# A change to a kernel

A Trainium2 kernel in raw Bass. Each change is traced through the code before it is run; then its result is given, and at the end why.

## The inputs

From the reference program:

~~~python
D_MODEL = 1024
BATCH = 1
SEQ = 1024
DEPTH = 1
DEC_BATCH = 8
DEC_SEQ = 1
PAST_LEN = 512
PAGE_SIZE = 128
N_META = 16
N_HEADS = 16
N_KV_HEADS = 4
HEAD_DIM = 64
ATTN_WIDTH = N_HEADS * HEAD_DIM
IDX_HEADS = 4
IDX_DIM = 64
TOP_K_MAX = 256
Q_BLOCK = 128
D_INNER = 2 * D_MODEL
SSD_HEAD_DIM = 64
SSD_HEADS = D_INNER // SSD_HEAD_DIM
SSD_GROUPS = 4
HEADS_PER_GROUP = SSD_HEADS // SSD_GROUPS
D_STATE = 128
CONV_W = 4
CONV_DIM = D_INNER + 2 * SSD_GROUPS * D_STATE
CHUNK = 128
D_FF = ((8 * D_MODEL // 3 + 127) // 128) * 128
EPS = 1e-6
IN_SPLITS = (ATTN_WIDTH, N_KV_HEADS * HEAD_DIM, N_KV_HEADS * HEAD_DIM, IDX_HEADS * IDX_DIM, IDX_DIM, IDX_HEADS,
             D_INNER, CONV_DIM, SSD_HEADS, D_MODEL, D_MODEL)
IN_COLS = sum(IN_SPLITS)
kernel_name = "hybrid_dsa_ssd_macaron_step"
~~~

The reference program's inputs, by name, type and shape:

~~~text
x_prompt: float32 [1, 1024, 1024]
x_sample: float32 [8, 1, 1024]
cache_k: float32 [1, 40, 128, 4, 64]
cache_v: float32 [1, 40, 128, 4, 64]
cache_kidx: float32 [1, 40, 128, 64]
state_ssm: float32 [1, 8, 32, 64, 128]
state_conv: float32 [1, 8, 3, 3072]
page_table: int32 [8, 4]
meta_tokens: float32 [16, 1024]
g_ffn1: float32 [1, 1024]
w_ffn1_gate: float32 [1, 1024, 2816]
w_ffn1_up: float32 [1, 1024, 2816]
w_ffn1_down: float32 [1, 2816, 1024]
g_mix: float32 [1, 1024]
w_in: float32 [1, 1024, 9060]
g_q: float32 [1, 64]
g_k: float32 [1, 64]
conv_w: float32 [1, 4, 3072]
conv_b: float32 [1, 3072]
dt_bias: float32 [1, 32]
a_log: float32 [1, 32]
d_skip: float32 [1, 32]
g_ssd_norm: float32 [1, 2048]
w_attn_out: float32 [1, 1024, 1024]
w_ssd_out: float32 [1, 2048, 1024]
w_o: float32 [1, 1024, 1024]
g_ffn2: float32 [1, 1024]
w_ffn2_gate: float32 [1, 1024, 2816]
w_ffn2_up: float32 [1, 1024, 2816]
w_ffn2_down: float32 [1, 2816, 1024]
~~~

## The kernel

This version passes the check below. Parts that the changes do not touch are left out, as marked.

~~~python
import functools
from contextlib import ExitStack
import concourse.bass as bass
from concourse import mybir
ALU = mybir.AluOpType
ACT = mybir.ActivationFunctionType
F32 = mybir.dt.float32
F32R = mybir.dt.float32r
BF16 = mybir.dt.bfloat16
I32 = mybir.dt.int32
U32 = mybir.dt.uint32
AX_X = mybir.AxisListType.X
P = 128
D = 1024
KD = D // P
META, SEQ, NS = 16, 1024, 8
L = META + SEQ
T = L + NS
# ... lines 19 to 21 left out
HD, NH, NKV = 64, 16, 4
TOPK = min(256, L // 4)
PAGES, PS = 4, 128
PAST = PAGES * PS
TOPK_S = min(256, (PAST + 1) // 4)
DI, DSTATE, SH, SG = 2048, 128, 32, 4
# ... lines 28 to 48 left out
class Chain:
    def __init__(self, eng, sem):
        self.eng, self.sem, self.n = eng, sem, 0
    def step(self, ins):
        ins.then_inc(self.sem, 1)
        self.n = self.n + 1
        return ins
    def run(self, ins):
        self.step(ins)
        self.settle()
    def settle(self):
        self.eng.wait_ge(self.sem, self.n)
def build(nc, A, O):
    ctx = ExitStack()
    with ctx:
        ctx.enter_context(nc.allow_non_contiguous_dma(reason="small parameter vectors"))
        def sem(name):
            return ctx.enter_context(nc.semaphore(name))
        BASE = 16512
        top = {}
        def at(name, shape, dt=F32, off=0):
            return nc.alloc_sbuf_tensor_at(name, shape, dt, offset=off)
# ... lines 71 to 73 left out
            def take(self, name, shape, dt=F32):
                n = 1
                for s in shape[1:]:
                    n *= s
                n = (n * (2 if dt == BF16 else 4) + 31) // 32 * 32
                t = at(name, shape, dt, self.cur)
                self.cur += n
                assert self.cur <= self.end, (name, self.cur - self.end)
                return t
        XB = KD * T * 4
# ... lines 84 to 86 left out
        R1 = r.cur
        X = r.take("X", [P, KD, T])
        wraw = r.take("wraw", [P, 2, 1024])
        WHI = r.cur
        whi = r.take("whi", [P, 2, 1024], F32R)
        wlo = r.take("wlo", [P, 2, 1024], F32R)
        ident = r.take("ident", [P, P])
# ... lines 94 to 96 left out
        delta8 = r.take("delta8", [P, NS, NS])
        hm = r.take("hm", [P, 2])
        rep = r.take("rep", [NS, P])
# ... lines 100 to 113 left out
        qis = r.take("qis", [P, 2, NS])
        kxs = r.take("kxs", [P, NS])
        kis = r.take("kis", [NS, 68])
        ksam = r.take("ksam", [NS, 256])
        vsam = r.take("vsam", [NS, 256])
# ... lines 119 to 122 left out
        hf = at("hf", [P, KD, T], F32, BASE + XB)
# ... lines 124 to 134 left out
        qT = at("qT", [P, KD, T], F32, R1)
# ... lines 136 to 172 left out
        SMP = a.cur
# ... lines 174 to 180 left out
        kout = at("kout", [P, NT, 256], F32, KOUT)
# ... lines 182 to 184 left out
        mb8 = a.take("mb8", [P, L], BF16)
# ... lines 186 to 188 left out
        NXB = DI // P
        xss = a.take("xss", [P, NB, NS])
        zss = a.take("zss", [P, NXB, NS])
        ys = a.take("ys", [P, NXB, NS])
# ... lines 193 to 199 stand in the diff
        k2lo = a.take("k2lo", [P, NKV, L], F32R)
        qs = a.take("qs", [P, 2, 2, KD, P], F32R)
        kgA_off = a.cur
        kgA = a.take("kgA", [P, HALFB, 256])
        kgB = at("kgB", [P, HALFB, 256], F32, R1 + XB)
        vg = at("vg", [P, NS * PAGES, 256], F32, BASE)
# ... lines 206 to 222 stand in the diff
        dt_t = at("dt_t", [SH, T], F32, SCR + T * 4)
        dl = at("dl", [SH, T], F32, SCR + 2 * T * 4)
        de = at("de", [SH, T], F32, SCR + 3 * T * 4)
        acsT = at("acsT", [SH, T], F32, SCR + 4 * T * 4)
        NCH = 1 + SEQ // P
        ttok = at("ttok", [P, NCH, TF], F32, ki2_off)
# ... lines 229 to 239 left out
        setA = ctx.enter_context(nc.psum_tensor("setA", [P, 3, 512], F32))
        setB = ctx.enter_context(nc.psum_tensor("setB", [P, 3, 512], F32))
        bankC = ctx.enter_context(nc.psum_tensor("bankC", [P, 512], F32))
        bankD = ctx.enter_context(nc.psum_tensor("bankD", [P, 512], F32))
        SETS = [setA, setB]
        CD = [bankC, bankD]
# ... lines 246 to 278 left out
        def load_tile(sp, n, half, slot, src, first=False):
# ... lines 280 to 344 left out
        for h in range(2):
            hs = slice(h * HD, (h + 1) * HD)
# ... lines 347 to 359 left out
        def act_rows(act):
# ... lines 361 to 365 left out
            for i, (dst, _, r0, n) in enumerate(ROWS):
                act.activation(dst[:, :], setB[:, 0, r0:r0 + n], ACT.Identity).then_inc(g1_loaded if i == 0 else rows_evac, 1)
            for h in range(2):
                hs = slice(h * HD, (h + 1) * HD)
# ... lines 370 to 373 left out
        def pe_rows(pe):
            pe.wait_ge(rows_loaded, 112)
            pe.transpose(setB[:, 0, 0:NROWS], vrows[:, :], ident[0:NROWS, 0:NROWS])
            pe.transpose(setB[:, 1, 0:NTAPS], trows[:, :], ident[0:NTAPS, 0:NTAPS]).then_inc(rows_T, 1)
# ... lines 378 to 393 left out
        def act_root(act, r, c):
            w = CH[c][1]
            act.wait_ge(ss_done, 3 * r + c + 1)
            act.activation(rt[:, c, 0:w], setB[:, c, 0:w], ACT.Sqrt, bias=eps[:, 0:1], scale=1.0 / D).then_inc(rt_done, 1)
# ... lines 398 to 423 left out
        def dve_scale(v, r, c, k):
            o, w = CH[c]
            ins = v.scalar_tensor_tensor(hf[:, k, o:o + w], X[:, k, o:o + w], NORMG[r][:, k:k + 1], rs[:, c, 0:w],
# ... lines 427 to 429 left out
        def dve_low(v, r, c):
            o, w = CH[c]
            for half in range(2):
                ks = slice(4 * half, 4 * half + 4)
                v.wait_ge(hr_done, 6 * r + 2 * c + half + 1)
                ins = v.tensor_tensor(hlo[:, ks, o:o + w], hf[:, ks, o:o + w], hhi[:, ks, o:o + w].bitcast(F32), ALU.subtract)
            ins.then_inc(h_ready, 1)
        def dve_norm(v, r, ch, first=0):
# ... lines 438 to 715 left out
        def pe_in(pe):
# ... lines 717 to 734 left out
            def index_scores(slot):
                for u in range(*IDX_SLOT[slot]):
                    t, h, o = IDX_UNITS[u]
                    pe.wait_ge(*((idx_relu, u - 1) if u >= 2 else (nrt_done, NU - 1 + u)))
                    hs = slice((h % 2) * HD, (h % 2) * HD + HD)
# ... lines 740 to 762 left out
        def act_in(act):
# ... lines 764 to 792 left out
            for j, (dst, k) in enumerate(HEADS):
                rows = SH if dst is dtT else P
# ... lines 795 to 812 left out
            def index_relu(slot):
                for u in range(*IDX_SLOT[slot]):
# ... lines 815 to 819 left out
                    act.activation(relu[0:qn, u % 2, 0:n], CD[u % 2][0:qn, 0:n], ACT.Relu).then_inc(idx_relu, 1)
            for j in range(2):
                for c, (o, w) in enumerate(CH):
                    act.wait_ge(gemm_done[j], 3 * (ORD_IN + 8) + c + 1)
                    act.activation(spill2[:, j, o:o + w], SETS[j][:, c, 0:w], ACT.Silu).then_inc(gemm_evac[j], 1)
# ... lines 825 to 849 left out
            def out(b):
                j = b % 2
                act.wait_ge(conv_done, b + 1)
                act.activation(cv[:, j, 0:L], cv[:, j, 0:L], ACT.Silu).then_inc(conv_silu, 1)
                act.wait_ge(conv_silu, b + 1)
                act.dma_start(xcD[b * P:(b + 1) * P, 0:L], cv[:, j, 0:L]).then_inc(slot_out[j], 16)
# ... lines 856 to 861 left out
        def spill_tile_pair(act, dst, func, q, m, i):
            for j in range(2):
                act.wait_ge(slot_out[j], m * 16)
                for c, (o, w) in enumerate(CH):
                    act.wait_ge(gemm_done[j], q * 3 + c + 1)
                    act.activation(spill[:, j, o:o + w], SETS[j][:, c, 0:w], func).then_inc(gemm_evac[j], 1)
                act.wait_ge(gemm_evac[j], q * 3 + 3)
                act.dma_start(dst[bass.ds(i * 256 + j * P, P), :], spill[:, j, :]).then_inc(slot_out[j], 16)
        def dve_in(v, ch):
            dve_norm(v, 1, ch, 1)
            dve_dt(v, ch)
            for t in range(NT + 1):
# ... lines 874 to 878 left out
                v.tensor_copy(vd, CD[t % 2][0:w, P:3 * P]).then_inc(tok_evac, 1)
# ... lines 880 to 905 left out
            for u, (t, h, o) in enumerate(IDX_UNITS):
# ... lines 907 to 911 left out
                else:
                    v.wait_ge(idx_acc, u)
                    v.scalar_tensor_tensor(dst, relu[0:qn, u % 2, 0:n], wi9[0:qn, t, h:h + 1], dst,
                                           ALU.mult, ALU.add).then_inc(idx_acc, 1)
# ... lines 916 to 947 left out
            def conv(b):
# ... lines 949 to 951 left out
                for tap in range(1, 4):
                    if tap > 1:
                        v.wait_ge(conv_step, 2 * b + tap - 1)
                    ins = v.scalar_tensor_tensor(out, xraw[:, j, 1 + tap:1 + tap + L], cw[:, b, tap:tap + 1], out,
# ... lines 956 to 968 left out
        GW = DI // SG
        HG = SH // SG
        GB = GW // P
        over = sem("phase_over")
# ... lines 973 to 980 stand in the diff
        s_done, s_masked, exp_done, o_done, o_evac, ot_done, ot_evac = (
            sem(n) for n in ("s_done", "s_masked", "exp_done", "o_done", "o_evac", "ot_done", "ot_evac"))
        pt_done = [sem("pt_doneC"), sem("pt_doneD")]
        pt_evac = [sem("pt_evacC"), sem("pt_evacD")]
        AU = [(t, pos) for t in range(NT) for pos in range(NH if t < NT - 1 else NKV)]
        UL = (NT - 1) * NH
        QP = P // 4
        tl_done, tl_evac = sem("tail_scores"), sem("tail_scores_evac")
        def query_tile(rows, t, h):
            if t < NT - 1:
                return qs[rows, t % 2, h, :, :]
            return qs[rows, t % 2, h, 0:2, :].rearrange("p c (g q) -> p (c g) q", q=QP)[:, :, 0:LAST]
# ... lines 993 to 1005 left out
        for t, _ in AU:
            DCOUNT.append(DCOUNT[-1] + sum(b for b, *_ in groups(t)))
# ... lines 1008 to 1014 stand in the diff
        a = Region(kgA_off, R1 - kgA_off)
        sconv = [a.take(f"sconv{i}", [NS * 3, HC]) for i in range(2)]
        csT = a.take("csT", [P, NB, NS * 3])
        ctmp = a.take("ctmp", [P, NB, NS])
        tailtok = [at("tailtok0", [24, HC], F32, WHI + 8192), at("tailtok1", [24, HC], F32, vtok_off)]
        a = Region(kgA_off, R1 - kgA_off)
        hs_ = a.take("hs", [P, 2, NXB, DSTATE])
        smb = a.take("smb", [P, 2, NXB, NS])
        bx = at("bx", [P, 2, NXB, DSTATE], F32, R1 + XB)
        bcb = at("bcb", [P, 2, 2 * SG * DSTATE], F32, WHI + 8192)
        hT = at("hT", [P, DI], F32, mboff)
# ... lines 1026 to 1032 left out
        h0_decayed, bx_ready, hn_ready, ys_done, ys_red, ys_ss, smp_in, ysr_ready, smp_norm = (
            sem("ssds_" + n) for n in ("decayed", "bx", "hn", "prod", "y", "ss", "in", "squares", "normed"))
        smp_act = sem("ssds_scalar_part")
        def sp_attn(sp):
# ... lines 1037 to 1045 left out
            sp.dma_start(zss[:, :, :], zD.rearrange("(b p) t -> p b t", p=P)[:, :, L:T]).then_inc(smp_loaded, 16)
# ... lines 1047 to 1076 left out
            for i in range(NS * PAGES):
                page_load(sp, kg_page(i), "cache_k", i, gathered)
            sp.wait_ge(prompt_over, 1)
            for i in range(NS * PAGES):
                page_load(sp, vg[:, i, :], "cache_v", i, v_gathered)
            sp.wait_ge(kt_evac, NT + 1)
            kp = O["k_prompt"][0, 0].rearrange("t h d -> t (h d)")
            sp.dma_start(kp[0:FULL, :].rearrange("(t p) f -> p t f", p=P), kout[:, 0:NT - 1, :]).then_inc(k_stored, 16)
            sp.dma_start(kp[FULL:L, :], kout[0:LAST, NT - 1, :]).then_inc(k_stored, 16)
            store(sp, O["k_sample"].rearrange("l b s h d -> (l b s) (h d)"), ksam[:, :])
# ... lines 1087 to 1095 stand in the diff
            page = sp.value_load(ptab[0:1, i:i + 1], min_val=0, max_val=src.shape[0] - 1)
            sp.dma_start(dst, src[bass.ds(page, 1), :, :].rearrange("a s f -> (a s) f")).then_inc(done, 16)
        def kg_page(i):
            return kgA[:, i, :] if i < HALFB else kgB[:, i - HALFB, :]
        def pool_attn(pool, ch):
            phase_over(pool, 0)
            def query_low(t):
                qn = QROWS[t]
                for h in range(2):
                    hs, other = slice(h * HD, h * HD + HD), slice((1 - h) * HD, (1 - h) * HD + HD)
                    pool.wait_ge(qs_hi, 2 * t + h + 1)
                    pool.tensor_tensor(query_tile(other, t, h), qT[hs, :, t * P:t * P + qn],
                                       query_tile(hs, t, h).bitcast(F32), ALU.subtract).then_inc(qs_ready, 1)
                    pool.wait_ge(qs_ready, 2 * t + h + 1)
            def taps():
# ... lines 1111 to 1114 left out
                for j, x_ in enumerate(srcs):
# ... lines 1116 to 1121 left out
                    pool.tensor_tensor(xss[:, :, :], xss[:, :, :], other, ALU.add).then_inc(cs_step, 1)
# ... lines 1123 to 1129 left out
            def sample_state(b):
                s = b % 2
                pool.wait_ge(h0_loaded[s], 16 * (b // 2) + 16)
                pool.tensor_tensor(hs_[:, s, :, :], hs_[:, s, :, :],
                                   smb[:, 1, :, b:b + 1].to_broadcast([P, NXB, DSTATE]), ALU.mult).then_inc(h0_decayed, 1)
# ... lines 1135 to 1137 left out
                pool.tensor_tensor(heads(bx[:, s, :, :]), by_group(0, s),
                                   smb[:, 0, :, b].rearrange("p (g k) -> p g k", g=SG).unsqueeze(3)
                                   .to_broadcast([P, SG, GB, DSTATE]), ALU.mult).then_inc(bx_ready, 1)
                pool.wait_ge(h0_decayed, b + 1)
                pool.wait_ge(bx_ready, b + 1)
                pool.tensor_tensor(hs_[:, s, :, :], hs_[:, s, :, :], bx[:, s, :, :], ALU.add).then_inc(hn_ready, 1)
# ... lines 1144 to 1151 left out
            for t in range(2, NT):
                pool.wait_ge(s_done, NH * (t - 1))
                query_low(t)
                if t == 2:
                    pool.wait_ge(tail_evac, 3)
                    pool.wait_ge(smp_act, 1)
# ... lines 1158 to 1161 left out
            dskb = dsk[:, :].unsqueeze(2).to_broadcast([P, NXB, NS])
            pool.wait_ge(ys_red, NS)
            ch.run(pool.tensor_tensor(ysr[:, :, :], xss[:, 0:NXB, :], dskb, ALU.mult))
            ch.run(pool.tensor_tensor(ys[:, :, :], ys[:, :, :], ysr[:, :, :], ALU.add))
            ch.run(pool.tensor_tensor(ys[:, :, :], ys[:, :, :], zss[:, :, :], ALU.mult))
            pool.tensor_tensor(ysr[:, :, :], ys[:, :, :], ys[:, :, :], ALU.mult).then_inc(ysr_ready, 1)
            pool.wait_ge(ysr_ready, 1)
            pool.wait_ge(prompt_over, 1)
            pool.memset(hT[:, :], 0.0).then_inc(hT_zero, 1)
# ... lines 1171 to 1176 stand in the diff
            def query(u):
                t, pos = AU[u]
                if t == NT - 1:
                    return qs[:, t % 2, pos % 2, pos // 2, :]
                return qs[:, t % 2, pos % 2, pos // 2, :]
            def tails():
                pe.wait_ge(o_evac, UL - 3)
                for g in range(NKV):
                    for k2 in (k2hi, k2lo):
                        mm = pe.matmul(setA[:, 2, g * LAST:(g + 1) * LAST], query(UL + g), k2[:, g, FULL:L],
# ... lines 1187 to 1235 left out
            def outputs(t):
                done = NH * (t + 1) + 2 if t < NT - 1 else len(AU)
                pe.wait_ge(o_evac, NH * (t + 1) if t < NT - 1 else len(AU))
# ... lines 1239 to 1260 left out
                if t and pos == 1:
                    outputs(t - 1)
            values(len(AU) - 1)
# ... lines 1264 to 1270 stand in the diff
                      start=True, stop=True).then_inc(ys_ss, 1)
            pe.wait_ge(s_rdy, 1)
            for b in range(NS + 1):
                if b < NS:
                    if b >= 2:
                        pe.wait_ge(s_idx_e, b - 1)
                    for pg in range(PAGES):
                        mm = pe.transpose(CD[b % 2][0:HD, pg * P:(pg + 1) * P], kidxg[:, b * PAGES + pg, :], ident[:, :])
                    mm.then_inc(s_idx, 1)
# ... lines 1280 to 1295 stand in the diff
                    pe.wait_ge(kt_evac, t - 1)
# ... lines 1297 to 1304 stand in the diff
            pe.wait_ge(kt_evac, NT + 1)
            pe.wait_ge(tail_evac, 5)
            pe.wait_ge(s_rdy, 2)
            for u in range(2 * NS + 1):
                if u < 2 * NS:
# ... lines 1310 to 1312 left out
                    for pg in range(PAGES):
                        mm = pe.transpose(CD[u % 2][:, pg * P:(pg + 1) * P], kg_page(b * PAGES + pg)[:, c * P:(c + 1) * P],
                                          ident[:, :])
                    mm.then_inc(s_kT, 1)
                if u >= 1:
                    b, c = (u - 1) // 2, (u - 1) % 2
                    pe.wait_ge(s_kTe, u)
                    pe.matmul(setB[:, 1, 0:1], qzz[:, u - 1, :], kT[:, c, L + b:L + b + 1], start=u == 1, stop=False)
                    pe.matmul(setB[:, 0, :], qzz[:, u - 1, :], kgT[:, b % 2, c, :], start=u == 1, stop=False)\
                        .then_inc(s_sc, 1)
# ... lines 1323 to 1344 stand in the diff
            act.wait_ge(slot_out[0], SSD_OUT0)
            act.wait_ge(slot_out[1], SSD_OUT0)
            phase_over(act, 0)
            def query_high(t):
                qn = QROWS[t]
                for h in range(2):
                    hs = slice(h * HD, h * HD + HD)
                    if t >= 2:
                        act.wait_ge(s_done, NH * (t - 1))
                    act.activation(query_tile(hs, t, h), qT[hs, :, t * P:t * P + qn], ACT.Identity).then_inc(qs_hi, 1)
# ... lines 1355 to 1365 left out
            def outputs(t):
                for half in range(2):
                    act.wait_ge(ot_done, 2 * t + half + 1)
                    if t < NT - 1:
                        act.activation(qT[:, 4 * half:4 * half + 4, t * P:(t + 1) * P],
                                       CD[half][:, :].rearrange("p (k q) -> p k q", q=P), ACT.Identity).then_inc(ot_evac, 1)
# ... lines 1372 to 1375 left out
            for u, (t, pos) in enumerate(AU):
# ... lines 1377 to 1396 left out
                if t == 0 and pos == 6:
                    act.wait_ge(smp_loaded, 80)
                    act.activation(smb[:, 1, :, :], smb[:, 1, :, :], ACT.Exp).then_inc(smp_act, 1)
                if t == 0 and pos == 12:
                    act.wait_ge(cs_step, 8)
                    act.activation(xss[:, :, :], xss[:, :, :], ACT.Silu).then_inc(tail_evac, 1)
# ... lines 1403 to 1417 stand in the diff
                dst = kout[0:w, t, :] if t < NT else ksam[:, :]
                act.activation(dst, CD[t % 2][0:w, 0:256], ACT.Identity).then_inc(kt_evac, 1)
            act.wait_ge(tail_done, 2)
            for i in range(2):
                act.activation(tailtok[i][:, :], SETS[i][0:24, :, :].rearrange("p a b -> p (a b)"), ACT.Identity)\
                    .then_inc(tail_evac, 1)
            act.wait_ge(tail_evac, 5)
            for i in range(2):
                cs_ = slice(i * HC, (i + 1) * HC)
                act.dma_start(O["conv_prompt"][0, 0][:, cs_], tailtok[i][LAST - 3:LAST, :]).then_inc(tail_saved, 16)
                act.dma_start(O["conv_sample"][0, :, 2][:, cs_], tailtok[i][LAST:24, :]).then_inc(tail_saved, 16)
            for u in range(2 * NS):
                b, c = u // 2, u % 2
                act.wait_ge(s_kT, u + 1)
                if b >= 2:
                    act.wait_ge(s_sc, 2 * (b - 2) + c + 1)
                act.activation(kgT[:, b % 2, c, :], CD[u % 2][:, :], ACT.Identity).then_inc(s_kTe, 1)
            act.wait_ge(s_sc, 2 * NS + 2)
            act.activation(ps_[:, 0:PAST + 1], ss_[:, 0:PAST + 1], ACT.Exp, bias=smn[:, 0:1], scale=-1.0,
                           accum_out=smn[:, 1:2]).then_inc(s_relu, 1)
            act.wait_ge(ys_ss, 2)
            act.activation(rss[:, :, :], rss[:, :, :], ACT.Sqrt, bias=eps[:, 0:1], scale=1.0 / GW).then_inc(smp_act, 1)
            act.wait_ge(tail_saved, 64)
            phase_over(act, 1)
        def dve_attn(v, ch):
            phase_over(v, 0)
            def mask(u):
# ... lines 1445 to 1450 left out
                if t == NT - 1:
# ... lines 1452 to 1457 left out
                    v.tensor_tensor_reduce(smx[:, s, FULL:L], stail[:, pos, :], mb8[:, FULL:L], -(HD ** -0.5), 3e38,
                                           ALU.add, ALU.min, low).then_inc(tl_evac, 1)
                    v.wait_ge(tl_evac, pos + 2)
                v.wait_ge(s_done, u + 1)
                v.tensor_tensor_reduce(smx[:, s, 0:w], SETS[s][:, :, :].rearrange("p a b -> p (a b)")[:, 0:w],
                                       bias, -(HD ** -0.5), low, ALU.add, ALU.min, nmax[:, s:s + 1]).then_inc(s_masked, 1)
# ... lines 1464 to 1483 left out
            def key_low(i):
                kv, h = i // 2, i % 2
                hs = slice(kv % 2 * HD, kv % 2 * HD + HD)
# ... lines 1487 to 1489 left out
            def sample_sum(b):
                v.wait_ge(ys_done, b + 1)
                v.tensor_reduce(ys[:, :, b], bx[:, b % 2, :, :], AX_X, ALU.add).then_inc(ys_red, 1)
# ... lines 1493 to 1498 left out
            for u, (t, pos) in enumerate(AU):
                dn = DCOUNT[u]
                for bank, b0, nb, kn in groups(t):
                    if bank == 1:
# ... lines 1503 to 1506 left out
                        v.tensor_copy(ptT[0:kn, u % 2, b0:b0 + nb, :],
                                      bankD[0:kn, 0:nb * P].rearrange("p (b q) -> p b q", q=P)).then_inc(pt_evac[1], 1)
# ... lines 1509 to 1515 left out
                    tail_mask(pos)
                if (t, pos) in SUMS:
                    sample_sum(SUMS[t, pos])
# ... lines 1519 to 1528 stand in the diff
                for c in range(2):
                    r0 = b * NH + c * 8
                    ins = v.tensor_tensor(qzz[:, 2 * b + c, r0:r0 + 8].rearrange("p (g h) -> p g h", h=2),
                                          qT[:, 4 * c:4 * c + 4, L + b:L + b + 1].to_broadcast([P, 4, 2]),
                                          hm[:, :].unsqueeze(1).to_broadcast([P, 4, 2]), ALU.mult)
            ins.then_inc(s_rdy, 1)
            v.wait_ge(ys_ss, 1)
            v.tensor_reduce(rss[:, :, :], setB[:, 2, 384:512].rearrange("p (g k b) -> p g b k", g=SG, b=NS), AX_X,
                            ALU.add).then_inc(ys_ss, 1)
            for b in range(NS):
# ... lines 1539 to 1562 stand in the diff
                v.max(t8, scs[:, 0:PAST + 1]).then_inc(topk_step, 1)
                v.wait_ge(topk_step, i * 2 + (n0 + 1))
                v.match_replace(scs[:, 0:PAST + 1], t8, scs[:, 0:PAST + 1], TAKEN).then_inc(topk_step, 1)
                v.wait_ge(topk_step, i * 2 + (n0 + 2))
            v.tensor_scalar(mss[:, 0:PAST + 1], scs[:, 0:PAST + 1], TAKEN * 0.5, MASKED, ALU.is_gt, ALU.mult)\
                .then_inc(s_top, 1)
            v.wait_ge(s_sc, 2 * NS + 1)
# ... lines 1570 to 1591 stand in the diff
        abc = [at("abc0", [P, SH, P], F32, ABC0), at("abc1", [P, SH, P], F32, BASE)]
        a = Region(AR, mboff - AR)
        y2 = a.take("y2", [P, 2, NXB, P])
        a = Region(mboff, AEND - mboff)
        a.cur += DI * 4
        zc = a.take("zc", [P, 2, NXB, P])
        es = at("es", [P, 2, HG, P], F32, WHI)
        ce = at("ce", [P, 2, HG, P], F32, WHI + 2 * HG * P * 4)
        xdt = a.take("xdt", [P, 2, GW])
# ... lines 1601 to 1640 left out
        def sp_ssd(sp):
# ... lines 1642 to 1656 left out
            def step(c, slot, used, nxt):
                o, w = tok0(c)
                sp.wait_ge(norm_ready, c * SG + SG)
                sp.dma_start(sD.rearrange("(b p) t -> p b t", p=P)[:, :, bass.ds(o, w)], y2[:, slot, :, 0:w])\
                    .then_inc(slot_out[slot], 16)
            sp.wait_ge(s_sc, 2 * NS)
# ... lines 1663 to 1666 left out
            sp.wait_ge(smp_norm, 1)
            sp.dma_start(sD.rearrange("(b p) t -> p b t", p=P)[:, :, L:T], ys[:, :, :]).then_inc(bc_stored, 16)
# ... lines 1669 to 1698 left out
        def pe_ssd(pe):
# ... lines 1700 to 1716 left out
            def step(c, slot, used, nxt):
                w = width(c)
                for g in range(SG):
                    s = g % 2
                    n = following(c, g, nxt)
                    if n is not None:
                        front(n[0], n[1], slot_of(c, g, slot), used if g < SG - 1 or slot == 0 else used + 1)
                    two = before(c, g, 2)
                    if two is not None:
                        ssq(*two)
                    wait_u(pe, m_ready, c, g, 0)
                    wait_u(pe, ce_ready, c, g, 0)
                    wait_u(pe, h_added, c, g, SG)
                    wait_u(pe, y2_ready, c, g, 2)
                    for e in range(HG):
                        m = e // 2
                        if e % 2 == 0:
# ... lines 1734 to 1742 stand in the diff
                    pe.matmul(SETS[s][:, 1, :], btok[0:w, s, :], xw[0:w, s, :], start=True, stop=True).then_inc(st_done, 1)
            pe.wait_ge(hT_zero, 2)
            front(0, 0, 0, 0)
            over_chunks(pe, step)
# ... lines 1747 to 1768 left out
        def act_ssd(act):
            def exps(c, g, slot, used):
                w, s = width(c), g % 2
                hs = slice(HG * g, HG * g + HG)
# ... lines 1773 to 1778 left out
                act.activation(ce[:, s, :, 0:w], abc[slot][:, hs, 0:w], ACT.Exp).then_inc(ce_exp, 1)
# ... lines 1780 to 1790 left out
            def ssq_copy(c, g, slot):
# ... lines 1792 to 1795 left out
                act.activation(ss4[:, slot, g, 0:w], bankD[:, 0:w], ACT.Identity).then_inc(ssq_copied, 1)
# ... lines 1797 to 1800 left out
            def step(c, slot, used, nxt):
                w = width(c)
                for g in range(SG):
                    s = g % 2
                    n = following(c, g, nxt)
                    if n is not None:
                        exps(n[0], n[1], slot_of(c, g, slot), used if g < SG - 1 or slot == 0 else used + 1)
                    two, one = before(c, g, 2), before(c, g, 1)
                    if two is not None:
                        ssq_copy(*two, slot if g >= 2 else 1 - slot)
                    if one is not None:
                        square(*one, slot if g >= 1 else 1 - slot)
                    if n is not None and nxt is None and g >= 1:
                        part_high(g - 1, 4 * NCH - 4)
            def part_high(c, ys):
                o, w = CH[c]
                act.wait_ge(y_done, ys)
                act.activation(hhi[:, :, o:o + w], qT[:, :, o:o + w], ACT.Identity).then_inc(part_hi, 1)
# ... lines 1819 to 1824 left out
        def pool_ssd(pool, ch):
            def scaled(c, g, slot):
                w, s = width(c), g % 2
                hs = slice(HG * g, HG * g + HG)
# ... lines 1829 to 1840 left out
            def step(c, slot, used, nxt):
                for g in range(SG):
                    n = following(c, g, nxt)
                    if n is not None:
                        scaled(n[0], n[1], slot_of(c, g, slot))
                    if nxt is None and g == SG - 1:
                        split_tile(pool, TILE_AO, raw_count(TILE_AO) + 3, 0, (y_done, 4 * NCH - 1))
                    hh_ = hT[:, g * GW:(g + 1) * GW].rearrange("p (e q) -> p e q", e=HG)
                    wait_u(pool, y_done, c, g, 0)
                    pool.tensor_tensor(hh_, hh_, cd[:, slot, HG * g:HG * g + HG].unsqueeze(2).to_broadcast([P, HG, HD]),
                                       ALU.mult).then_inc(hc_done, 1)
# ... lines 1852 to 1854 left out
        def dve_ssd(v, ch):
            def seg(c, g, slot, used):
# ... lines 1857 to 1862 left out
                hs = slice(HG * g, HG * g + HG)
# ... lines 1864 to 1876 left out
            def weights(c, g, slot):
# ... lines 1878 to 1880 left out
                v.tensor_tensor(es[0:w, s, :, 0:w], es[0:w, s, :, 0:w],
                                cbm[0:w, s, 0:w].unsqueeze(1).to_broadcast([w, HG, w]), ALU.mult).then_inc(m_ready, 1)
# ... lines 1883 to 1890 left out
            def state(c, g):
                wait_u(v, st_done, c, g, 0)
                wait_u(v, hc_done, c, g, 0)
                hs = slice(g * GW, (g + 1) * GW)
                v.tensor_tensor(hT[:, hs], hT[:, hs], SETS[g % 2][:, 1, :], ALU.add).then_inc(h_added, 1)
            def norm(c, slot):
# ... lines 1897 to 1899 left out
                v.reciprocal(ss4[:, slot, :, 0:w], ss4[:, slot, :, 0:w]).then_inc(rstd_ready, 1)
                v.wait_ge(rstd_ready, c + 1)
                for g in range(SG):
                    bs = slice(GB * g, GB * g + GB)
                    v.tensor_tensor(y2[:, slot, bs, 0:w], y2[:, slot, bs, 0:w],
                                    ss4[:, slot, g:g + 1, 0:w].to_broadcast([P, GB, w]), ALU.mult).then_inc(norm_ready, 1)
            def step(c, slot, used, nxt):
                for g in range(SG):
                    n = following(c, g, nxt)
                    ns = slot_of(c, g, slot)
                    if n is not None:
                        seg(n[0], n[1], ns, used if g < SG - 1 or slot == 0 else used + 1)
                    one = before(c, g, 1)
                    if one is not None:
                        gate(*one, slot if g else 1 - slot, used if g or slot == 1 else used - 1)
                        state(*one)
                    if n is not None:
                        weights(n[0], n[1], ns)
                    if g == 2 and not (isinstance(c, int) and c == 0):
                        norm(c - 1, 1 - slot)
# ... lines 1920 to 2036 left out
        def dve_part_scaled(v, s, src):
            for c, (o, w) in enumerate(CH):
                v.wait_ge(part_hi, 3 * s + c + 1)
                for k in range(KD):
                    b = KD * (s - 1) + k
                    ins = v.scalar_tensor_tensor(hlo[:, k, o:o + w], src[:, k, o:o + w], gssd[:, b:b + 1],
# ... lines 2043 to 2215 left out
def kernel(**inputs):
# ... lines 2217 to 2221 left out
    for name in _INS:
        a = np.ascontiguousarray(inputs[name])
        arrays["in_" + name] = a
        ins[name] = nc.dram_tensor("in_" + name, a.shape, mybir.dt.from_np(a.dtype), kind="ExternalInput").ap()
# ... lines 2226 to 2230 left out
~~~

## The check

Each version is built for the chip and then run in the instruction-level simulator with its race detector on. The run must end, and the outputs must be finite and agree with the reference within bounds. A version can fail by a data race, a semaphore race, a deadlock, NaN or inf, wrong values, a read of memory that it has not written, or a refusal by the build. The simulator fills memory that was never written with NaN and refuses most reads of bytes that still belong to an earlier tile.

## Change 1, to the kernel above

~~~diff
--- before.py
+++ after.py
@@ -193,7 +193,6 @@
         ysr = a.take("ysr", [P, NXB, NS])
         rss = a.take("rss", [P, SG, NS])
         assert a.cur <= AEND - 128
-        vflat = at("vflat", [1, NS, 256], F32, R1 + XB)
         HALFB = NS * PAGES // 2
         a = Region(BASE, 2 * XB)
         k2hi = a.take("k2hi", [P, NKV, L], F32R)
@@ -206,17 +205,22 @@
         a = Region(SMP, kidxg_off - SMP)
         kxT = a.take("kxT", [P, 2, PAST])
         kgT = a.take("kgT", [P, 2, 2, PAST])
-        qz = a.take("qz", [P, 2, NS, NS])
+        qz = a.take("qz", [HD, NS, 4 * NS])
         qzz = a.take("qzz", [P, 2 * NS, P])
+        PW = P - 2 * NS
+        ptZ = at("ptZ", [P, PAGES, PW + NS * P], F32, SMP)
+        assert PAGES * (PW + NS * P) * 4 <= a.cur - SMP
         SW = PAST + 8
         scs = a.take("scs", [NS, SW])
-        relus = a.take("relus", [NS, SW])
+        relus = a.take("relus", [4 * NS, SW])
         mss = a.take("mss", [NS, SW])
         ss_ = a.take("ss_", [P, SW])
         ps_ = a.take("ps_", [P, SW])
-        ptS = a.take("ptS", [P, PAGES, P])
-        pnT = a.take("pnT", [1, P])
-        dg = a.take("dg", [NS, NS])
+        osum = a.take("osum", [P, 256])
+        pown = a.take("pown", [P, NS])
+        pnZ = a.take("pnZ", [NS, P])
+        wrow = a.take("wrow", [NS, 4 * NS])
+        wcol = a.take("wcol", [4 * NS, NS])
         smn = a.take("smn", [P, 4])
         TF = 3 * SH
         dn = at("dn", [SH, T], F32, SCR)
@@ -973,8 +977,7 @@
         def phase_over(eng, i):
             eng.drain().then_inc(over, 1)
             eng.wait_ge(over, 5 * i + 5)
-        kt_done, kt_evac, gathered, vflat_loaded = (
-            sem(n) for n in ("kt_done", "kt_evac", "gathered", "vflat_loaded"))
+        kt_done, kt_evac, gathered = (sem(n) for n in ("kt_done", "kt_evac", "gathered"))
         k_stored = sem("k_stored")
         k2_hi, k2_ready, qs_hi, qs_ready = (sem(n) for n in ("k2_hi", "k2_ready", "qs_hi", "qs_ready"))
         v_gathered, prompt_over = sem("v_gathered"), sem("prompt_attn_over")
@@ -1008,7 +1011,7 @@
         s_idx, s_idx_e, s_row, s_row_e, s_pv = (sem(n) for n in ("smp_key_T", "smp_key_evac", "smp_row", "smp_row_evac", "smp_pv"))
         s_dots, s_relu, s_top, s_rdy = (sem(n) for n in ("smp_dots", "smp_relu", "smp_topk", "smp_ready"))
         s_kT, s_kTe = sem("smp_kT"), sem("smp_kT_evac")
-        s_sc, s_exp, s_pT, s_pTe = (sem(n) for n in ("smp_scores", "smp_exp", "smp_pT", "smp_pT_evac"))
+        s_sc, s_exp, s_pT, s_pTe, s_zero = (sem(n) for n in ("smp_scores", "smp_exp", "smp_pT", "smp_pT_evac", "smp_zeroed"))
         tail_done, tail_evac, tail_saved = sem("tail_done"), sem("tail_evac"), sem("tail_saved")
         st_loaded, cs_step = sem("conv_state_loaded"), sem("sample_conv_step")
         HC = CONVD // 2
@@ -1087,9 +1090,6 @@
             sp.wait_ge(v_gathered, 16 * NS * PAGES)
             sp.wait_ge(k_stored, 32)
             sp.wait_ge(tail_done, 2)
-            sp.wait_ge(s_kT, 2 * NS)
-            sp.dma_start(vflat[0:1, :, :], vsam[:, :]).then_inc(vflat_loaded, 16)
-            sp.wait_ge(vflat_loaded, 16)
         def page_load(sp, dst, cache, i, done):
             src = A[cache][0]
             src = src.rearrange("n s h d -> n s (h d)") if cache != "cache_kidx" else src
@@ -1171,6 +1171,8 @@
             pool.wait_ge(s_idx, NS)
             pool.tensor_tensor(diag[:, :, :], ident[:, :].unsqueeze(1).to_broadcast([P, NXB, P]),
                                dsk[:, :].unsqueeze(2).to_broadcast([P, NXB, P]), ALU.mult).then_inc(hT_zero, 1)
+            pool.wait_ge(s_sc, 2 * NS)
+            pool.memset(ptZ[:, :, :], 0.0).then_inc(s_zero, 1)
             phase_over(pool, 1)
         def pe_attn(pe):
             phase_over(pe, 0)
@@ -1264,7 +1266,6 @@
             outputs(NT - 1)
             pe.wait_ge(ot_evac, 2 * NT)
             pe.drain().then_inc(prompt_over, 1)
-            SC = [setA[:, 0, :], setA[:, 1, :], setB[:, 0, :], setB[:, 1, :]]
             pe.wait_ge(gathered, 16 * 2 * NS * PAGES)
             pe.wait_ge(ysr_ready, 1)
             pe.matmul(setB[:, 2, 384:512], ones[:, :], ysr[:, :, :].rearrange("p k b -> p (k b)"),
@@ -1280,16 +1281,15 @@
                 if b >= 1:
                     a_ = b - 1
                     pe.wait_ge(s_idx_e, b)
-                    for h in range(4):
-                        hs = slice((h % 2) * HD, (h % 2) * HD + HD)
-                        mm = pe.matmul(SC[h][0:NS, :], qz[hs, h // 2, a_, :], kxT[hs, a_ % 2, :],
-                                       start=a_ == 0, stop=a_ == NS - 1)
-                    mm.then_inc(s_dots, 1)
-            pe.wait_ge(ys_ss, 2)
-            for h in range(4):
-                hs = slice((h % 2) * HD, (h % 2) * HD + HD)
-                mm = pe.matmul(SETS[h % 2][0:NS, 2, h * NS:(h + 1) * NS], qis[hs, h // 2, :], kxs[hs, :], start=True, stop=True)
-            mm.then_inc(s_dots, 1)
+                    pe.matmul(setB[0:4 * NS, 0, 0:1], qz[:, a_, :], kxs[0:HD, a_:a_ + 1], start=a_ == 0, stop=a_ == NS - 1)
+                    pe.matmul(setA[0:4 * NS, 0, :], qz[:, a_, :], kxT[0:HD, a_ % 2, :],
+                              start=a_ == 0, stop=a_ == NS - 1).then_inc(s_dots, 1)
+            pe.wait_ge(s_rdy, 3)
+            pe.transpose(setA[0:4 * NS, 2, 0:NS], wrow[:, :], ident[0:NS, 0:NS]).then_inc(s_row, 1)
+            pe.wait_ge(s_relu, 2)
+            pe.wait_ge(s_row_e, 1)
+            pe.matmul(setB[0:NS, 1, 0:1], wcol[:, :], relus[:, PAST:PAST + 1], start=True, stop=True)
+            pe.matmul(setA[0:NS, 1, :], wcol[:, :], relus[:, 0:PAST], start=True, stop=True).then_inc(s_row, 1)
             for t in range(NT + 1):
                 o, w = (t * P, QROWS[t]) if t < NT else (L, NS)
                 if t >= 2:
@@ -1297,8 +1297,8 @@
                 for k in range(2):
                     mm = pe.transpose(CD[t % 2][0:w, k * P:k * P + P], kT[:, k, o:o + w], ident[:, :])
                 mm.then_inc(kt_done, 1)
-            pe.wait_ge(s_relu, 8)
-            pe.wait_ge(s_row, 4)
+            pe.wait_ge(ys_ss, 2)
+            pe.wait_ge(s_row_e, 2)
             for b in range(NB):
                 mm = pe.transpose(SETS[b // 12][0:24, b % 12 // 4, b % 4 * P:(b % 4 + 1) * P], rtail[:, b, :], ident[:, :])
             mm.then_inc(tail_done, 1)
@@ -1323,22 +1323,23 @@
             pe.wait_ge(s_top, 1)
             pe.matmul(setB[:, 0, :], rep[:, :], mss[:, 0:PAST], start=False, stop=True)
             pe.matmul(setB[:, 1, 0:1], rep[:, :], mss[:, PAST:PAST + 1], start=False, stop=True).then_inc(s_sc, 1)
-            pe.wait_ge(s_exp, 1)
+            pe.wait_ge(s_relu, 3)
             for pg in range(PAGES):
                 mm = pe.transpose(bankC[:, pg * P:(pg + 1) * P], ps_[:, pg * P:(pg + 1) * P], ident[:, :])
             mm.then_inc(s_pT, 1)
-            pe.transpose(bankD[0:1, 0:P], ps_[:, PAST:PAST + 1], ident[:, :]).then_inc(s_pT, 1)
+            pe.wait_ge(s_exp, 1)
+            pe.transpose(bankD[0:NS, 0:P], pown[:, :], ident[:, :]).then_inc(s_pT, 1)
             pe.wait_ge(s_pTe, 2)
-            pe.wait_ge(vflat_loaded, 16)
             pe.wait_ge(v_gathered, 16 * NS * PAGES)
             for b in range(NS):
-                for c in range(2):
-                    rows = slice(b * NH + c * 8, b * NH + c * 8 + 8)
-                    for pg in range(PAGES):
-                        pe.matmul(setA[:, 0, rows], vg[:, b * PAGES + pg, c * P:(c + 1) * P], ptS[:, pg, rows],
-                                  start=pg == 0, stop=False)
-                    mm = pe.matmul(setA[:, 0, rows], vflat[0:1, b, c * P:(c + 1) * P], pnT[0:1, rows],
-                                   start=False, stop=True)
+                for pg in range(PAGES):
+                    pe.matmul(setA[:, 0, 0:256], ptZ[:, pg, PW * (b + 1):PW * (b + 1) + P], vg[:, b * PAGES + pg, :],
+                              start=b == 0 and pg == 0, stop=False)
+            pe.wait_ge(s_pTe, 3)
+            pe.matmul(setA[:, 0, 0:256], pnZ[:, :], vsam[:, :], start=False, stop=True).then_inc(s_pv, 1)
+            pe.wait_ge(s_pTe, 4)
+            for c in range(2):
+                mm = pe.transpose(setA[:, 1, c * P:(c + 1) * P], osum[:, c * P:(c + 1) * P], ident[:, :])
             mm.then_inc(s_pv, 1)
             phase_over(pe, 1)
         def act_attn(act):
@@ -1403,15 +1404,9 @@
                 if pos == 4 and t < NT - 1:
                     query_high(t + 1)
             outputs(NT - 1)
-            SC = [setA[:, 0, :], setA[:, 1, :], setB[:, 0, :], setB[:, 1, :]]
-            for h in range(4):
-                act.wait_ge(s_dots, NS + 1)
-                if h:
-                    act.wait_ge(s_row_e, h)
-                    act.wait_ge(s_relu, 2 * h)
-                act.activation(relus[:, 0:PAST], SC[h][0:NS, :], ACT.Relu).then_inc(s_relu, 1)
-                act.wait_ge(s_row, h + 1)
-                act.activation(relus[:, PAST:PAST + 1], smn[0:NS, h:h + 1], ACT.Relu).then_inc(s_relu, 1)
+            act.wait_ge(s_dots, NS)
+            act.activation(relus[:, 0:PAST], setA[0:4 * NS, 0, :], ACT.Relu).then_inc(s_relu, 1)
+            act.activation(relus[:, PAST:PAST + 1], setB[0:4 * NS, 0, 0:1], ACT.Relu).then_inc(s_relu, 1)
             for t in range(NT + 1):
                 w = QROWS[t] if t < NT else NS
                 act.wait_ge(kt_done, t + 1)
@@ -1519,10 +1514,12 @@
             result(len(AU) - 1)
             v.wait_ge(o_evac, len(AU))
             v.wait_ge(ot_evac, 2 * NT)
-            for k in range(2):
-                ch.step(v.tensor_tensor(qz[:, k, :, :], delta8[:, :, :],
-                                        qis[:, k, :].unsqueeze(1).to_broadcast([P, NS, NS]), ALU.mult))
+            for h in range(4):
+                hs = slice((h % 2) * HD, (h % 2) * HD + HD)
+                ch.step(v.tensor_tensor(qz[:, :, h * NS:(h + 1) * NS], delta8[hs, :, :],
+                                        qis[hs, h // 2, :].unsqueeze(1).to_broadcast([HD, NS, NS]), ALU.mult))
             ch.step(v.memset(qzz[:, :, :], 0.0))
+            ch.step(v.tensor_scalar(kis[:, HD:68], kis[:, HD:68], (HD ** -0.5) * (4 ** -0.5), None, ALU.mult))
             ch.settle()
             v.tensor_scalar(smn[:, :], ident[:, 0:4], 0.0, None, ALU.mult).then_inc(s_rdy, 1)
             for b in range(NS):
@@ -1539,24 +1536,17 @@
                 v.wait_ge(s_idx, b + 1)
                 if b >= 2:
                     v.wait_ge(s_dots, b - 1)
-                v.tensor_copy(kxT[0:HD, b % 2, :], CD[b % 2][0:HD, :])
-                v.tensor_copy(kxT[HD:P, b % 2, :], CD[b % 2][0:HD, :]).then_inc(s_idx_e, 1)
-            v.wait_ge(s_dots, NS + 1)
-            v.wait_ge(s_rdy, 2)
-            ch.settle()
-            ch.run(v.tensor_scalar(kis[:, HD:68], kis[:, HD:68], (HD ** -0.5) * (4 ** -0.5), None, ALU.mult))
-            for h in range(4):
-                v.tensor_tensor_reduce(dg[:, :], SETS[h % 2][0:NS, 2, h * NS:(h + 1) * NS], ident[0:NS, 0:NS], 1.0, 0.0,
-                                       ALU.mult, ALU.add, smn[0:NS, h:h + 1]).then_inc(s_row, 1)
-                v.wait_ge(s_row, h + 1)
-                v.wait_ge(s_relu, 2 * h + 2)
-                if h == 0:
-                    v.tensor_scalar(scs[:, 0:PAST + 1], relus[:, 0:PAST + 1], kis[:, HD:HD + 1], None, ALU.mult)\
-                        .then_inc(s_row_e, 1)
-                else:
-                    v.scalar_tensor_tensor(scs[:, 0:PAST + 1], relus[:, 0:PAST + 1], kis[:, HD + h:HD + h + 1],
-                                           scs[:, 0:PAST + 1], ALU.mult, ALU.add).then_inc(s_row_e, 1)
-                v.wait_ge(s_row_e, h + 1)
+                v.tensor_copy(kxT[0:HD, b % 2, :], CD[b % 2][0:HD, :]).then_inc(s_idx_e, 1)
+                if b == 1:
+                    v.tensor_tensor(wrow[:, :].rearrange("p (h b) -> p h b", h=4),
+                                    ident[0:NS, 0:NS].unsqueeze(1).to_broadcast([NS, 4, NS]),
+                                    kis[:, HD:68].unsqueeze(2).to_broadcast([NS, 4, NS]), ALU.mult).then_inc(s_rdy, 1)
+            v.wait_ge(s_row, 1)
+            v.tensor_copy(wcol[:, :], setA[0:4 * NS, 2, 0:NS]).then_inc(s_row_e, 1)
+            v.wait_ge(s_row, 2)
+            v.tensor_copy(scs[:, PAST:PAST + 1], setB[0:NS, 1, 0:1])
+            v.tensor_copy(scs[:, 0:PAST], setA[0:NS, 1, :]).then_inc(s_row_e, 1)
+            v.wait_ge(s_row_e, 2)
             t8 = top8[0:NS, :]
             n0 = 2 * (TOPK // 8) * (NT - 2)
             for i in range(TOPK_S // 8):
@@ -1570,22 +1560,30 @@
             ch.step(v.tensor_scalar(ss_[:, 0:PAST], setB[:, 0, :], -(HD ** -0.5), None, ALU.mult))
             ch.run(v.tensor_scalar(ss_[:, PAST:PAST + 1], setB[:, 1, 0:1], -(HD ** -0.5), None, ALU.mult))
             v.tensor_reduce(smn[:, 0:1], ss_[:, 0:PAST + 1], AX_X, ALU.min).then_inc(s_sc, 1)
-            v.wait_ge(s_relu, 9)
-            ch.run(v.reciprocal(smn[:, 2:3], smn[:, 1:2]))
-            v.tensor_scalar(ps_[:, 0:PAST + 1], ps_[:, 0:PAST + 1], smn[:, 2:3], None, ALU.mult).then_inc(s_exp, 1)
-            v.wait_ge(s_pT, 2)
-            v.tensor_copy(ptS[:, :, :], bankC[:, :].rearrange("p (g r) -> p g r", r=P)).then_inc(s_pTe, 1)
-            v.tensor_copy(pnT[0:1, :], bankD[0:1, 0:P]).then_inc(s_pTe, 1)
             v.wait_ge(smp_act, 2)
             ch.run(v.reciprocal(rss[:, :, :], rss[:, :, :]))
             v.tensor_tensor(ys[:, :, :].rearrange("p (g k) b -> p g k b", g=SG),
                             ys[:, :, :].rearrange("p (g k) b -> p g k b", g=SG),
                             rss[:, :, :].unsqueeze(2).to_broadcast([P, SG, GB, NS]), ALU.mult).then_inc(smp_norm, 1)
+            v.wait_ge(s_relu, 3)
+            v.tensor_copy(pown[:, :], ps_[:, PAST:PAST + 1].to_broadcast([P, NS])).then_inc(s_exp, 1)
+            ch.run(v.reciprocal(smn[:, 2:3], smn[:, 1:2]))
+            v.wait_ge(s_pT, 1)
+            v.wait_ge(s_zero, 1)
+            for c in range(2):
+                v.tensor_copy(ptZ[:, 2 * c:2 * c + 2, PW:].rearrange("p g (b r) -> p g b r", r=P)[:, :, :, 0:NH],
+                              bankC[:, c * 256:(c + 1) * 256].rearrange("p (g b r) -> p g b r", g=2, r=NH)).then_inc(s_pTe, 1)
+            v.wait_ge(s_pT, 2)
+            v.tensor_tensor(pnZ[:, :], bankD[0:NS, 0:P], rep[:, :], ALU.mult).then_inc(s_pTe, 1)
             v.wait_ge(s_pv, 1)
-            for hf in range(2):
-                hs = slice(hf * HD, hf * HD + HD)
-                ch.step(v.tensor_copy(qT[hs, :, L:T],
-                                      setA[hs, 0, 0:P].rearrange("p (b j h) -> p j b h", b=NS, h=2)[:, :, :, hf]))
+            v.tensor_scalar(osum[:, :], setA[:, 0, 0:256], smn[:, 2:3], None, ALU.mult).then_inc(s_pTe, 1)
+            v.wait_ge(s_pv, 2)
+            for c in range(2):
+                for hf in range(2):
+                    hs = slice(hf * HD, hf * HD + HD)
+                    ch.step(v.tensor_copy(qT[hs, 4 * c:4 * c + 4, L:T],
+                                          setA[hs, 1, c * P:(c + 1) * P]
+                                          .rearrange("p (b j h) -> p j b h", b=NS, h=2)[:, 4 * c:4 * c + 4, :, hf]))
             phase_over(v, 1)
         ABC0 = BASE + 32768
         xc = [at("xc0", [P, NB, P], F32, ABC0 + SH * P * 4), at("xc1", [P, NB, P], F32, BASE + SH * P * 4)]
@@ -1734,9 +1732,11 @@
                             pe.matmul(SETS[s][:, 0, m * P:m * P + w], diag[:, GB * g + m, :], xc[slot][:, GB * g + m, 0:w],
                                       start=True, stop=False)
                         out = SETS[s][(e % 2) * HD:(e % 2 + 1) * HD, 0, m * P:m * P + w]
-                        pe.matmul(out, xdt[0:w, s, e * HD:(e + 1) * HD], es[0:w, s, e, 0:w], start=False, stop=False)
-                        mm = pe.matmul(out, hT[:, (HG * g + e) * HD:(HG * g + e + 1) * HD], ce[:, s, e, 0:w],
-                                       start=False, stop=True)
+                        head = isinstance(c, int) and c == 0
+                        mm = pe.matmul(out, xdt[0:w, s, e * HD:(e + 1) * HD], es[0:w, s, e, 0:w], start=False, stop=head)
+                        if not head:
+                            mm = pe.matmul(out, hT[:, (HG * g + e) * HD:(HG * g + e + 1) * HD], ce[:, s, e, 0:w],
+                                           start=False, stop=True)
                     mm.then_inc(y_done, 1)
                     wait_u(pe, xw_ready, c, g, 0)
                     wait_u(pe, h_added, c, g, 2)
~~~

### Trace

1. Hunks in order.
   - Allocations: `vflat` goes. `qz` becomes `[HD, NS, 4*NS]`. `ptZ` is laid over `SMP`. `relus` grows to 32 partitions. `ptS`, `pnT`, `dg` go. `osum`, `pown`, `pnZ`, `wrow`, `wcol` come.
   - Semaphores: `vflat_loaded` goes, `s_zero` comes.
   - SP: the `vflat` DMA and its waits go.
   - Pool: waits `s_sc` 16, clears `ptZ`, increments `s_zero`.
   - PE: index dots go to setA bank 0 and setB bank 0; `wrow` is transposed into setA bank 2; weighted sums go to setA and setB bank 1; the `ys_ss` 2 wait moves; value products go to setA bank 0, then transposes to setA bank 1.
   - ACT: two relus in place of eight.
   - DVE: `qz`, `kis` scaling, `wrow`, `wcol`, `scs`, `pown`, `ptZ`, `pnZ`, `osum`, `qT`; the `rss` work moves earlier.
   - SSD: chunk 0 skips the `hT` matmul.

2. Space. From `SMP`: `kxT` 4096 B, `kgT` 8192, `qz` 8·32·4 = 1024, `qzz` 8192, to offset 21504. `ptZ` needs 4·1136·4 = 18176, so the assert holds. Per partition the region drops 512+2048+512+32 = 3104 B (old `qz`, `ptS`, `pnT`, `dg`) and gains 1024+1024+32+512+128+32 = 2752. It shrinks.

3. Does `ptZ` overwrite live tiles? It covers `kxT`, `kgT`, `qz` and the first 4864 B of `qzz`. `s_sc` is incremented once per `u` from 1 to 16, on the second score matmul. The Trainium skill's TensorE page says matmuls start and complete in program order, so 16 means every read of these four is done. PE had by then waited `s_kTe` 16 and `s_idx_e` 8, so the writers are ordered too. DVE writes `ptZ` only after `v.wait_ge(s_zero, 1)`. Later reads by PE follow `s_pTe` 2. Closed.

4. Window arithmetic. DVE writes sample b's 16 columns at 112+128b. The matmul window starts at 112(b+1), so they sit at 16b within it, the right output rows. Could a neighbour leak in? For b=0 the window is 112 to 240 and sample 1 starts at 240. For b=3 it is 448 to 576; sample 2 ends at 384, sample 4 starts at 624. For b=7 it is 896 to 1024; sample 6 ends at 896. None leaks, and the rest was zeroed. The widest write ends at 1024, within 1136.

5. Index scores. `qz[:, a, h*8+b']` is `delta8` times `qis` of head h, sample b'. For odd h both inputs start at partition 64 and the output at 0; the two inputs share a quadrant, so the Vector-engine hang rule is not met. The old copy into `kxT[HD:P]` from partitions 0 to 63 shows the shift is expressed. Only a = b' contributes, so row h·8+b' accumulates exactly its own sample. The old code used `kxs[hs, :]` for both halves as the same key, so `kxs[0:HD]` suffices. `kxT` slots: at b=2 DVE waits `s_dots` 1, at b=7 `s_dots` 6, which frees the slot of b-2. The two groups sit in different banks.

6. Weights. `wrow[b'', h*8+b]` is ident times scaled `kis`. The scaling is in the `ch.step` run that `ch.settle()` closes before the loop. The third `s_rdy` comes at b=1, after 1 (`smn`) and 2 (`qzz`), all from DVE, so PE's wait for 3 has one meaning. The transpose of [8,32] gives [32,8] in setA bank 2; DVE copies it and sets `s_row_e` 1. PE then also waits `s_relu` 2. `wcol` [32,8] against `relus` [32,512] sums the heads per sample into [8,512]. The formula is unchanged.

7. PSUM banks. ACT reads banks 0 of setA and setB after `s_dots` 8. PE meanwhile touches setA bank 2 only. DVE reads banks 1 after `s_row` 2 while PE writes C and D. Is bank 2 of setB overwritten too early now that the `ys_ss` wait moved? Between its old and new place PE writes no setB bank 2; `pe.wait_ge(ys_ss, 2)` stands before the `rtail` transposes that do. `s_row_e` 2 and `s_relu` 2 cover the other banks. `kt` transposes start after `s_idx_e` 8. Closed.

8. Could the order now stall? PE needs `s_rdy` 3, given inside the loop DVE reaches freely. DVE needs `s_row` 1, which waits for nothing later of DVE. ACT's relus need only `s_dots`. Later DVE stops on `smp_act` 2; ACT gives it after its exp, which needs `s_sc` 18, already issued by DVE, and `ys_ss` 2. Then `s_relu` 3 is that exp. PE gives `s_pT` 1 on `s_relu` 3, and `s_pT` 2 on `s_exp` 1, which DVE gives before its `s_pT` waits. Pool's memset needs only `s_sc` 16. No cycle.

9. Values. `s_pTe` counts 1, 2 (`ptZ`), 3 (`pnZ`), 4 (`osum`), all DVE; `s_pv` 1, 2, both PE. `pnZ` is broadcast `pown`, transposed to [8,128], times `rep`: one PSUM input, one SBUF. Its matmul against `vsam` [8,256] adds each row's own token and carries the stop. `vsam` was filled before `phase_over` 0, so its bytes exist. Clearing: only b=0, pg=0 has start, over all 128 rows and 256 columns. `osum` applies 1/sum after `ch.run`, with the pointer scalar settled. Transpose c puts features of KV heads 2c and 2c+1 on partitions; j in 4c to 4c+3 with half `hf` picks the head that matches, the same rows as the old c slices. setA's tail data was read by `tail_evac` 5.

10. SP without the waits on `s_kT` and `vflat_loaded`. The next SP wait visible in `sp_ssd` is `sp.wait_ge(s_sc, 2 * NS)`, stronger than `s_kT` 16. The loads behind it are left out. The printed `xc0` (BASE+49152 to 61440) falls on `kgA`, read out by then; it does not reach `ptZ`. `hT` at `mboff` was already cleared while the `SMP` tiles were live, and `zc` follows it. Some of the layout is left out, so an overlap with the longer-lived `ptZ` cannot be wholly excluded.

11. SSD chunk 0. `hT` is zero there, so the omitted product is zero. `stop=head` closes each head on the `xdt` matmul, `mm` is defined on both paths, and `y_done` is still incremented once. Waits on `ce_ready` and `h_added` keep their counts. The zeroed `hT` is still needed by Pool and DVE and still made.

12. Weighing. No race, stall or shape fault was found. The riskiest access is Pool's memset of `ptZ` over `kgT` and `qzz`, closed by `pool.wait_ge(s_sc, 2 * NS)`; the remaining doubt is the left-out loads and layout. The forecast is that the version passes.

Verdict before the run: it passes the check (chance of passing: 85 in 100).

### Result

The version passed the check. It also gave the right result on a Trainium2 chip.

## Why change 1 passed

A near version deadlocked:

~~~text
DeadlockException: Deadlock detected!
simulate(): machine quiescent with 20 timeline(s) still parked — deadlock:
  core 0 I-15028: parked on SemWait { wait: SyncWait { sync_type: semaphore, id: 221, ant_name: Some("chunk_loaded0"), wait_mode: sem_ge_imm, wait_value: Some(128), wait_reg: None }, receive_overhead_ns: 8 }
  core 0 I-1869: parked on SemWait { wait: SyncWait { sync_type: semaphore, id: 219, ant_name: Some("ssds_normed"), wait_mode: sem_ge_imm, wait_value: Some(1), wait_reg: None }, receive_overhead_ns: 0 }
[cut]
~~~

From that version to this one:

~~~diff
--- before.py
+++ after.py
@@ -1561,4 +1561,9 @@
             ch.run(v.tensor_scalar(ss_[:, PAST:PAST + 1], setB[:, 1, 0:1], -(HD ** -0.5), None, ALU.mult))
             v.tensor_reduce(smn[:, 0:1], ss_[:, 0:PAST + 1], AX_X, ALU.min).then_inc(s_sc, 1)
+            v.wait_ge(smp_act, 2)
+            ch.run(v.reciprocal(rss[:, :, :], rss[:, :, :]))
+            v.tensor_tensor(ys[:, :, :].rearrange("p (g k) b -> p g k b", g=SG),
+                            ys[:, :, :].rearrange("p (g k) b -> p g k b", g=SG),
+                            rss[:, :, :].unsqueeze(2).to_broadcast([P, SG, GB, NS]), ALU.mult).then_inc(smp_norm, 1)
             v.wait_ge(s_relu, 3)
             v.tensor_copy(pown[:, :], ps_[:, PAST:PAST + 1].to_broadcast([P, NS])).then_inc(s_exp, 1)
~~~

The change moves the normalising block, and with it the only printed increment of `smp_norm`. The sample result leaves by `sp.wait_ge(smp_norm, 1)`, followed by the DMA of `ys` into `sD`. The block's last instruction, ending `.then_inc(smp_norm, 1)`, lets SP go on.

The near version lacks exactly that block. `smp_norm` is created as "ssds_" plus "normed", and the message shows I-1869 parked on `ssds_normed` at 1: no instruction is left to raise it. I-15028, parked on `chunk_loaded0` at 128, is likely a consumer of loads queued behind the stopped SP; those lines are left out and the message does not name the pair. The rule comes from the code and the message: a wait whose only increment has been removed never ends.

The new place also closes no cycle. The block waits for `smp_act` 2. ACT gives it after the softmax exp, which waits for `s_sc` at 18, and after `ys_ss` 2. DVE issues the eighteenth `s_sc` increment immediately before the block and `ys_ss` 2 much earlier. PE's moved wait, `pe.wait_ge(ys_ss, 2)`, still precedes the `rtail` transposes that rewrite bank 2 of `setB`.

The trace in hindsight. The forecast was right. Step 8 decided it by following `smp_act` 2 back to `s_sc` 18, but it never followed `smp_norm` on to SP, the link that the near version breaks.

Step 10 is false in "falls on `kgA`". `k2hi`, `k2lo` and `qs` take 16640 + 16640 + 16384 = 49664 bytes, so the first 512 bytes of `xc0`, from BASE+49152, lie on `qs`; only the rest falls on `kgA`.

Step 9's "`vsam` was filled before `phase_over` 0" rests on left-out lines, as do the contents of `delta8` and `rep`, and step 10's layout. The pass settles the doubt about a harmful `ptZ` overlap for this run.

To carry over. When a block is moved within an engine's stream, list every semaphore it raises, find each waiter on other engines, and check that the block's own waits depend on nothing issued after its new place.
